# A change to a kernel

A Trainium2 kernel in raw Bass. Each change is traced through the code before it is run; then its result is given, and at the end why.

## The inputs

From the reference program:

~~~python
D_MODEL = 1024
BATCH = 1
SEQ = 512
DEPTH = 1
HEAD_DIM = 64
MIX_WIDTH = D_MODEL
A_WIDTH = D_MODEL // 4
A_HEADS = A_WIDTH // HEAD_DIM
A_DK = HEAD_DIM
A_DV = HEAD_DIM
B_WIDTH = D_MODEL // 2
B_BLOCKS = B_WIDTH // HEAD_DIM
B_CONV = 4
LRU_C = 8.0
C_WIDTH = MIX_WIDTH - A_WIDTH - B_WIDTH
C_HEADS = C_WIDTH // HEAD_DIM
C_DV = HEAD_DIM
C_DK = C_DV // 2
C_GATE_RANK = 16
C_GATE_NORM = 16.0
CHUNK = 64
D_FF = 2688
FFN_CONV = 3
EPS = 1e-6
F_FLOOR = 1e-20
IN_SIZES = (A_HEADS * A_DK, A_HEADS * A_DK, A_HEADS * A_DV, A_HEADS * A_DV,
            B_WIDTH, B_WIDTH,
            C_HEADS * C_DK, C_HEADS * C_DK, C_WIDTH, C_WIDTH, C_GATE_RANK)
IN_SPLITS = tuple(int(s) for s in np.cumsum(IN_SIZES)[:-1])
IN_COLS = int(sum(IN_SIZES))
DEPTH_2 = 2
Q_BLOCK = 128
N_MIXERS = 2
DIFF_HEADS = 8
DIFF_HEAD_DIM = D_MODEL // (2 * DIFF_HEADS)
SB_HEADS = 16
SB_HEAD_DIM = D_MODEL // SB_HEADS
N_GROUPS = 4
EXPERTS_PER_GROUP = 8
N_EXPERTS = N_GROUPS * EXPERTS_PER_GROUP
def setup_inputs(seed=0):
    out = dict(first_inputs(seed))
    for name, value in second_inputs(seed + 1).items():
        if name != "x":
            out[name + "_2"] = value
    return out
def setup_inputs(seed=0):
    import zlib
    import numpy as np
    out = dict(_drawn_inputs(seed))
    spreads = {}
    factors = {'rg_b_a': 4.77,
     'rg_b_x': 3.14,
     'gla_b_gate': 3.288,
     'gla_norm': 2.746,
     'norm1_g_2': 4.777,
     'norm2_g_2': 3.682,
     'diff_lambda_q2_2': 4.326,
     'diff_lambda_k2_2': 8.0,
     'diff_subln_g_2': 6.368,
     'router_group_b_2': 6.657,
     'router_expert_b_2': 7.187,
     'final_norm_g_2': 2.954}
    for name, (base, spread) in spreads.items():
        noise = np.random.default_rng([zlib.crc32(name.encode()), seed]).standard_normal(out[name].shape)
        drawn = base * np.exp(spread * noise) if base else spread * noise
        out[name] = jnp.asarray(drawn.astype(out[name].dtype))
    for name, factor in factors.items():
        out[name] = (out[name] * factor).astype(out[name].dtype)
    return out
~~~

## The kernel

This version passes the check below. Parts that the changes do not touch are left out, as marked.

~~~python
# ... lines 1 to 3 stand in the diff
ALU = mybir.AluOpType
ACT = mybir.ActivationFunctionType
AX_X = mybir.AxisListType.X
F32 = mybir.dt.float32
I32 = mybir.dt.int32
U8 = mybir.dt.uint8
P = 128
T = 512
TT = T // P
# ... lines 13 to 16 left out
HEAD = 64
A_W, B_W, C_W = 256, 512, 256
A_TILES, B_TILES = A_W // P, B_W // P
C_DK = 32
B_TAPS, FFN_TAPS = 4, 3
# ... lines 22 to 26 left out
GATE_NORM = 16.0
LEVELS = (64, 32, 16, 8, 4, 2, 1)
# ... lines 29 to 32 left out
E = GROUPS * PER_GROUP
# ... lines 34 to 36 left out
EXTRA = 2 * T // BLOCK
# ... lines 38 to 55 left out
    def link(self, ins):
        self.after(self.mark(ins))
# ... lines 58 to 64 left out
class Stream:
    def __init__(self, kit, landed):
        self.kit, self.landed, self.pieces, self.count, self.at = kit, landed, [], [0] * RING, []
    def add(self, loads, group, used, used_at):
        slot = len(self.pieces) % RING
        self.count[slot] += 16 * len(loads)
        self.at.append(self.count[slot])
# ... lines 72 to 93 left out
def squares_scalar(act, k, s, tt, x_ready):
    x_ready(act, tt)
    col = slice(tt, tt + 1)
    act.activation(s.xn[:, tt, :], k.x[:, tt, :], ACT.Square, accum_out=s.ss[:, col]).then_inc(s.sems["sq"], 1)
    s.after(act, "var", tt + 1)
    act.activation(s.rt[:, col], s.vr[:, col], ACT.Sqrt).then_inc(s.sems["root"], 1)
def rstd_vector(dve, s, tt):
    col = slice(tt, tt + 1)
    s.after(dve, "sq", tt + 1)
    dve.tensor_scalar(s.vr[:, col], s.ss[:, col], 1.0 / D, EPS, ALU.mult, ALU.add).then_inc(s.sems["var"], 1)
    s.after(dve, "root", tt + 1)
    dve.reciprocal(s.rstd[:, col], s.rt[:, col]).then_inc(s.sems["rstd_set"], 1)
# ... lines 106 to 115 left out
def turned_scalar(act, k, s, tt):
    s.after(act, "turned", tt + 1)
    for c in range(4, KD):
        ins = act.activation(k.hT[:, c, tt * P:(tt + 1) * P], s.banks(tt)[1][:, (c - 4) * P:(c - 3) * P], ACT.Identity,
                             bias=s.shift(c), scale=s.gain(c))
# ... lines 121 to 124 left out
        ins = dve.tensor_scalar(k.hT[:, c, tt * P:(tt + 1) * P], s.banks(tt)[0][:, c * P:(c + 1) * P], s.gain(c), s.shift(c),
                                ALU.mult, ALU.add)
    ins.then_inc(s.sems["hT_dve"], 1)
def hT_ready(eng, s, tiles=TT):
    s.after(eng, "hT_act", tiles)
    s.after(eng, "hT_dve", tiles)
# ... lines 131 to 136 left out
        mm = pe.matmul(out, w[:, c, cols], x[:, c, :], start=(c == 0), stop=(c == chunks - 1))
    return mm
def tokens(pe, out, x, tt, w, chunks=KD):
    for c in range(chunks):
        mm = pe.matmul(out, x[:, c, tt * P:(tt + 1) * P], w[:, c, :], start=(c == 0), stop=(c == chunks - 1))
    return mm
# ... lines 143 to 156 stand in the diff
PREPS = 2 + len(LEVELS)
N_LEVELS = len(LEVELS) + 1
def unit_of(t, kind, i=0, pair=0):
    base = 10 * t
    if kind == "turn":
        return base
    if kind == "state":
        return base + 1
    return base + 2 + (i if t < 2 else 2 * i + pair)
UNITS = unit_of(2, "level", N_LEVELS - 1, 1) + 1
A_UNITS = unit_of(2, "turn")
def tile_units(t):
    pairs = (0,) if t < 2 else (0, 1)
# ... lines 170 to 175 stand in the diff
        self.dk = HEAD if t < 2 else C_DK
        self.heads = P // self.dk
        self.q = k.qA[:, t, :] if t < 2 else k.qC
        self.key = k.keyA[:, t, :] if t < 2 else k.kC
        self.cum = k.lfA[:, t, :] if t < 2 else k.lfC
        self.v = k.VA if t < 2 else k.VC
# ... lines 182 to 185 left out
def main_bank(k, j):
    return k.ps[:, JOB_POSITION[j] % 2, :]
# ... lines 188 to 190 left out
def first_block_tensor(pe, k):
    s = k.s
    def free(j):
        if job_count(j) > 2:
            pe.wait_ge(s.main_emptied, job_count(j) - 2)
    def w_in_job(j):
        free(j)
        bank = main_bank(k, j)
# ... lines 199 to 223 left out
        mm.then_inc(s.main_done, 1)
    def unit(t, kind, i, pair):
        tile = k.tiles[t]
        if kind == "out":
            return out_pair(tile, pair)
        u = unit_of(t, kind, i, pair)
        if u >= 2:
            pe.wait_ge(s.unit_emptied, u - 1)
        a, b = unit_banks(k, u)
        if kind == "turn":
            pe.wait_ge(s.prep_ready, PREPS * t + 1)
            for c in range(TT - 1):
                mm = pe.transpose(a[:, c * P:(c + 1) * P], k.kd[:, c * P:(c + 1) * P], k.ident[:, :])
        elif kind == "state":
            pe.wait_ge(s.unit_emptied, u)
            pe.wait_ge(s.main_emptied, job_count(7 if t < 2 else GATE_JOB - 1))
            for c in range(TT - 1):
                out = a[:, c * P:(c + 1) * P] if t < 2 else (a, b)[c // 2][:, c % 2 * 256:c % 2 * 256 + 256]
                mm = pe.matmul(out, k.kdT[:, c, :], tile.v[:, c, tile.v0:tile.v0 + tile.width], start=True, stop=True)
        else:
            if i < len(LEVELS):
                pe.wait_ge(s.prep_ready, PREPS * t + 3 + i)
                left = right = k.qk[:, i % 2, :]
            else:
                left, right = tile.key, tile.q
            for c in range(TT):
                tok = slice(c * P, (c + 1) * P)
                for n, out in enumerate((a, b)):
                    rows = tile.rows(2 * pair + n)
                    mm = pe.matmul(out[:, tok], left[rows, tok], right[rows, tok], start=True, stop=True)
        mm.then_inc(s.unit_done, 1)
    def out_pair(tile, pair):
        t = tile.t
        u = unit_of(t, "level", N_LEVELS - 1, pair)
        pe.wait_ge(s.unit_emptied, u + 1)
        pe.wait_ge(s.main_emptied, job_count(7 if t < 2 else GATE_JOB - 1))
        if t == 2 and pair == 0:
            pe.wait_ge(s.A_normed, 1)
            pe.wait_ge(s.A_emptied, 2)
        for c in range(TT):
            head = 2 * t if t < 2 else 2 * pair
            col = c % 2 * 256 + head * HEAD
            out = k.ps[:, 2 + c // 2, col:col + P]
# ... lines 267 to 273 left out
        mm.then_inc(s.out_done, 1)
    def turn_outputs(ready):
        pe.wait_ge(ready, 1)
        for f in range(2):
            for tt in range(TT):
                mm = pe.transpose(k.ps[:, 2 + f, tt * P:(tt + 1) * P], k.onorm[:, tt, f * P:(f + 1) * P], k.ident[:, :])
            mm.then_inc(s.out_turned, 1)
    def modulate(a):
        j = ADA_JOB + a
        free(j)
        n = k.ada_piece[a]
        k.stream1.wait(pe, n)
        for c in range(KD):
            g = c % 4
            mm = pe.matmul(main_bank(k, j)[32 * g:32 * g + 32, :], k.cond[:, c, :], k.w(n)[:, c, :],
                           start=(c < 4), stop=(c >= 4), skip_group_check=True)
        mm.then_inc(s.main_done, 1)
# ... lines 291 to 293 left out
    for tt in range(TT):
        if tt + 1 < TT:
            if tt + 1 == TT - 1:
                pe.wait_ge(s.cols_ready, 1)
            turn_tensor(pe, k, first, tt + 1)
        hT_ready(pe, first, tt + 1)
# ... lines 300 to 335 stand in the diff
    pe.wait_ge(s.oT_pool, B_TILES)
    pe.wait_ge(s.unit_emptied, UNITS)
    first, second = k.w_out_piece, k.w_out_piece + 1
    k.stream1.wait(pe, first)
    def project(n, bank, tt, chunks):
        for c in chunks:
            mm = pe.matmul(k.ps[:, bank, :], k.oT[:, c, tt * P:(tt + 1) * P], k.w(n)[:, c, :],
# ... lines 343 to 346 left out
    turn_outputs(s.C_normed)
    pe.wait_ge(s.C_emptied, 2)
    pe.wait_ge(s.main_emptied, JOBS_1)
# ... lines 350 to 355 left out
def first_block_scalar(act, k):
    s = k.s
    items = [("kd", 0), ("q0", 0)] + [("level", i) for i in range(len(LEVELS))]
    def empty(j):
        act.wait_ge(s.main_done, job_count(j))
        bank = main_bank(k, j)
        if j < 2:
            ins = act.copy(k.qA[:, j, :], bank)
        elif j < 4:
            act.activation(k.lfA[:, j - 2, :], bank, ACT.Sigmoid)
            ins = act.activation(k.keyA[:, j - 2, :], bank, ACT.Sigmoid, scale=-1.0)
        elif j < 12:
            ins = act.copy(k.xb[:, j - 8, B_TAPS - 1:], bank)
        elif j < 16:
            ins = act.copy(k.gg[:, j - 12, :], bank)
        elif j == 16:
            ins = act.mul(k.qC, bank, C_DK ** -0.5)
        elif j == 17:
            ins = act.copy(k.kC, bank)
        elif j == 18:
            ins = act.copy(k.lr[:, :], bank[0:RANK, :])
        elif j < GATE_JOB:
            act.copy(k.VC[:, j - 19, 0:256], bank[:, 0:256])
            ins = act.activation(k.VC[:, j - 19, 256:512], bank[:, 256:512], ACT.Silu)
        elif j == GATE_JOB:
            ins = act.activation(k.lfC, bank, ACT.Identity, bias=k.col("gla_b", 0), scale=1.0)
        elif j < ADA_JOB:
            t, g = divmod(j - B_GATE_JOB, 2)
            if g == 0:
                if t == 0:
                    act.wait_ge(s.A_normed, 1)
                ins = act.activation(k.ga[:, t, :], bank, ACT.Sigmoid, bias=k.col("rg_b_a", t), scale=1.0)
            else:
                ins = act.activation(k.xb[:, t, B_TAPS - 1:], bank, ACT.Sigmoid, bias=k.col("rg_b_x", t), scale=1.0)
        else:
            a = j - ADA_JOB
            part, out = k.part[:, a % 2, :], s.row_out[a % 2]
            if a >= 2:
                act.wait_ge(out, 16 * (a // 2))
            act.copy(part, bank).then_inc(s.main_emptied, 1)
            act.wait_ge(s.main_emptied, job_count(j))
            act.dma_start(k.mod_parts[:, a * 512:(a + 1) * 512], part[0:P:32, :]).then_inc(out, 16)
            return
        ins.then_inc(s.main_emptied, 1)
    def prep(t, kind, i):
        tile = k.tiles[t]
        if kind == "q0":
            act.wait_ge(s.cum_ready, t + 1)
            if t == 2:
                act.wait_ge(s.out_done, 1)
            act.activation(k.q0[:, t % 2, :], tile.cum, ACT.Exp).then_inc(s.exp_ready, 1)
            return
        n = (PREPS - 1) * t + (0 if kind == "kd" else 1 + i)
        act.wait_ge(s.arg_ready, n + 1)
        arg = k.arg[:, n % 2, :]
        act.activation(arg, arg, ACT.Exp).then_inc(s.exp_ready, 1)
    def head_norm(ready, m):
        act.wait_ge(s.out_done, ready)
        if m == 1:
            act.wait_ge(s.B_sqrt_used, B_TILES)
        act.activation(k.onorm[:, :, :].rearrange("p t c -> p (t c)"), k.ps[:, 2:4, :].rearrange("p b c -> p (b c)"), ACT.Square).then_inc(s.osq, 1)
        act.wait_ge(s.ovar, m + 1)
        act.activation(k.hrt[:, m, :], k.hvar[:, m, :], ACT.Sqrt).then_inc(s.oroot, 1)
    act.wait_ge(s.cols_ready, 1)
    act.activation(k.sp_e[:, :], k.cols_of("rg_lambda"), ACT.Abs).then_inc(s.par_act, 1)
    act.wait_ge(s.par_act, 1)
    act.activation(k.sp_e[:, :], k.sp_e[:, :], ACT.Exp, scale=-1.0).then_inc(s.par_act, 1)
    act.wait_ge(s.lb_arg, 1)
    act.activation(k.lb_e[:, :], k.lb_e[:, :], ACT.Exp).then_inc(s.par_act, 1)
    act.wait_ge(s.cond_landed, 16)
# ... lines 426 to 478 stand in the diff
        act.copy(k.oT[:, 6 + f, :], k.ps[:, 2 + f, :]).then_inc(s.C_emptied, 1)
def first_block_vector(dve, k, ch):
    s = k.s
    n_units = [0]
    dve.wait_ge(s.cols_ready, 1)
    lb = k.cols_of("lower")
    dve.tensor_tensor(k.lb_e[:, :], lb, lb, ALU.subtract).then_inc(s.lb_arg, 1)
    dve.wait_ge(s.par_act, 3)
# ... lines 487 to 490 left out
    dve.wait_ge(s.par_act, 2)
    ch.link(dve.tensor_scalar(k.sp_x[:, :], k.sp_e[:, :], 2.0, None, ALU.add))
    dve.reciprocal(k.sp_x[:, :], k.sp_x[:, :]).then_inc(s.sp_recip, 1)
    dve.wait_ge(s.par_act, 4)
    dve.tensor_copy(k.cond[:, :, :], k.cvec[:, :].unsqueeze(2).to_broadcast([P, KD, 32])).then_inc(s.cond_ready, 1)
    for t in range(A_TILES):
        dve.wait_ge(s.main_emptied, job_count(2 + t))
# ... lines 498 to 503 left out
        ins = dve.tensor_scalar(f, f, 2.0 ** -60, None, ALU.max)
# ... lines 505 to 509 left out
    dve.wait_ge(s.ln_ready, 1)
    for t in range(A_TILES):
        ch.link(dve.tensor_tensor(k.lfA[:, t, :], k.lfA[:, t, :], k.f2[:, t, :], ALU.add))
    def cumulate(t):
        cum = k.tiles[t].cum
        for c in range(TT):
            part = cum[:, c * P:(c + 1) * P]
            ins = dve.tensor_tensor_scan(part, k.ones[:, :], part, 0.0, ALU.mult, ALU.add)
        ins.then_inc(s.cum_ready, 1)
        dve.wait_ge(s.cum_ready, t + 1)
    def prep(t, kind, i):
        tile = k.tiles[t]
        n = (PREPS - 1) * t + (0 if kind == "kd" else 1 + i)
        p = PREPS * t + {"kd": 0, "q0": 1}.get(kind, 2 + i)
        dve.wait_ge(s.exp_ready, p + 1)
        if kind == "kd":
            if t:
                dve.wait_ge(s.unit_done, unit_of(t - 1, "turn") + 1)
            ins = dve.tensor_tensor(k.kd[:, :], tile.key, k.arg[:, n % 2, :], ALU.mult)
        elif kind == "q0":
            q0 = k.q0[:, t % 2, :]
            ins = dve.tensor_tensor(q0, q0, tile.q, ALU.mult)
        else:
            if i >= 2:
                dve.wait_ge(s.unit_done, unit_of(t, "level", i - 2, 1 if t == 2 else 0) + 1)
            elif t:
                dve.wait_ge(s.unit_done, unit_of(t, "turn"))
            seg = {"l": LEVELS[i], "h": 2}
            out = k.qk[:, i % 2, :].rearrange("p (s h l) -> p s h l", **seg)
            e = k.arg[:, n % 2, :].rearrange("p (s h l) -> p s h l", **seg)
            kk = tile.key.rearrange("p (s h l) -> p s h l", **seg)
            qq = tile.q.rearrange("p (s h l) -> p s h l", **seg)
            dve.tensor_tensor(out[:, :, 0, :], kk[:, :, 0, :], e[:, :, 0, :], ALU.mult)
            ins = dve.tensor_tensor(out[:, :, 1, :], qq[:, :, 1, :], e[:, :, 1, :], ALU.mult)
        ins.then_inc(s.prep_ready, 1)
    def empty(t, kind, i=0, pair=0):
        tile = k.tiles[t]
        u = unit_of(t, kind, i, pair)
        assert u == n_units[0]
        n_units[0] += 1
        dve.wait_ge(s.unit_done, u + 1)
        a, b = unit_banks(k, u)
        if kind == "turn":
            if t:
                dve.wait_ge(s.out_done, t)
            ins = dve.tensor_copy(k.kdT[:, :, :].rearrange("p c d -> p (c d)"), a[:, 0:3 * P])
        elif kind == "state":
# ... lines 557 to 575 left out
        else:
            mask = k.masks[:, i, :].unsqueeze(1).to_broadcast([P, TT, P])
            if i == 0 and pair == 0 and t:
                dve.wait_ge(s.out_done, t)
            if i == 0 and t == 0:
                dve.wait_ge(s.masks_ready, 1)
                dve.wait_ge(s.S_clear, 1)
            if i:
                dve.wait_ge(s.unit_emptied, u if t < 2 else u - 1)
            for n, bank in enumerate((a, b)):
# ... lines 586 to 594 stand in the diff
        prep(t, "q0", 0)
        prep(t, "level", 0)
        prep(t, "level", 1)
        empty(t, "turn")
        empty(t, "state")
        for i in range(N_LEVELS):
            for pair in range(1 if t < 2 else 2):
# ... lines 602 to 610 stand in the diff
        dve.wait_ge(s.B_a, t + 1)
        ch.after(m)
# ... lines 613 to 618 stand in the diff
        dve.tensor_tensor_scan(gi, a, xc, 0.0, ALU.mult, ALU.add).then_inc(s.B_scan, 1)
    def head_norm(m, v, normed):
        dve.wait_ge(s.osq, m + 1)
        sq = k.onorm[:, :, :].rearrange("p t (h d) -> p (t h) d", d=HEAD)
        ch.link(dve.tensor_reduce(k.hss[:, m, :], sq, AX_X, ALU.add))
        dve.tensor_scalar(k.hvar[:, m, :], k.hss[:, m, :], 1.0 / HEAD, EPS, ALU.mult, ALU.add).then_inc(s.ovar, 1)
        dve.wait_ge(s.oroot, m + 1)
        ch.link(dve.reciprocal(k.hrs[:, m, :], k.hrt[:, m, :]))
        ch.link(dve.tensor_tensor(sq, k.ps[:, 2:4, :].rearrange("p b (x d) -> p (b x) d", d=HEAD),
# ... lines 628 to 653 stand in the diff
    dve.wait_ge(s.gains_landed, 16 * 6)
    for tt in range(TT):
        dve.wait_ge(s.w_out_done, tt + 1)
        for half in range(2):
            xs = k.x[:, tt, half * 512:(half + 1) * 512]
            dve.tensor_tensor(xs, xs, k.ps[:, 4 * half + tt, :], ALU.add).then_inc(s.x1_ready, 1)
# ... lines 660 to 664 left out
def first_block_gpsimd(pool, k):
    s = k.s
    ch = Chain(pool, s.pool_chain)
    make_constants(pool, k, ch)
    def prep(t, kind, i):
        tile = k.tiles[t]
        n = (PREPS - 1) * t + (0 if kind == "kd" else 1 + i)
        if n >= 2:
            t2, m = divmod(n - 2, PREPS - 1)
            pool.wait_ge(s.prep_ready, PREPS * t2 + (1 if m == 0 else 2 + m))
        arg = k.arg[:, n % 2, :]
        if kind == "kd":
            pool.wait_ge(s.cum_ready, t + 1)
            c = tile.cum.rearrange("p (c i) -> p c i", c=TT)
            ins = pool.tensor_tensor(arg.rearrange("p (c i) -> p c i", c=TT), c[:, :, P - 1:P].to_broadcast([P, TT, P]), c, ALU.subtract)
        else:
            half = LEVELS[i]
            c = tile.cum.rearrange("p (s h l) -> p s h l", h=2, l=half)
            out = arg.rearrange("p (s h l) -> p s h l", h=2, l=half)
            mid = c[:, :, 0, half - 1:half].to_broadcast([P, T // (2 * half), half])
            pool.tensor_tensor(out[:, :, 0, :], mid, c[:, :, 0, :], ALU.subtract)
            ins = pool.tensor_tensor(out[:, :, 1, :], c[:, :, 1, :], mid, ALU.subtract)
        ins.then_inc(s.arg_ready, 1)
    def gate_gain(v, cols, at):
        pool.wait_ge(s.main_emptied, job_count(at))
        pool.tensor_tensor(v[:, :, 256:512], v[:, :, 256:512], cols.unsqueeze(1).to_broadcast([P, TT, 256]), ALU.mult)\
            .then_inc(s.gw_ready, 1)
    def softplus():
# ... lines 693 to 705 left out
        pool.tensor_scalar(k.sp8n[:, :], y[:, :], -LRU_C, None, ALU.mult).then_inc(s.par_pool, 1)
    softplus()
    pool.wait_ge(s.small_landed, 48)
    pool.wait_ge(s.VA_gated, 1)
    gate_gain(k.VA, k.normw[:, 0:256], 7)
    for t in (0, 1):
        for kind, i in [("kd", 0)] + [("level", i) for i in range(len(LEVELS))]:
            prep(t, kind, i)
# ... lines 714 to 727 stand in the diff
        pool.tensor_tensor(k.oT[:, 2 + t, :], k.xb[:, t, B_TAPS - 1:], k.gg[:, t, :], ALU.mult).then_inc(s.oT_pool, 1)
def gate_tiles(c):
    return range(4 * c, min(4 * c + 4, FT))
FFN_PIECES = (FT + 3) // 4
DOWN_CHUNKS = [(0, 8), (8, 8), (16, 5)]
DOWN_ORDER = [(0, 0), (0, 1), (1, 0), (1, 1), (0, 2), (1, 2)]
def ffn_tensor(pe, k):
    s = k.s
    norm = k.norms[1]
    def project(g, val, tok=slice(0, T)):
# ... lines 738 to 741 left out
    early, late = slice(0, T - P), slice(T - P, T)
# ... lines 743 to 763 left out
    def down(half, r, tt):
        c0, nc_ = DOWN_CHUNKS[r]
        w = k.stream1.view(k.down_piece + DOWN_ORDER.index((half, r)), chunks=nc_)
# ... lines 767 to 770 left out
    for n, (half, r) in enumerate(DOWN_ORDER[:4]):
# ... lines 772 to 782 left out
def ffn_scalar(act, k):
    s = k.s
    def gelu(g):
# ... lines 786 to 788 left out
        act.activation(k.gelu[:, g % 4, :], k.conv[:, g % 2, :], ACT.Gelu_apprx_tanh).then_inc(s.ffn_gelu, 1)
    act.wait_ge(s.ffn_pads, 1)
    for g in range(FT + 1):
        if g < FT:
# ... lines 793 to 795 left out
            act.copy(k.gpad[:, g % 2, FFN_TAPS - 1:], k.ps[:, g % 4, :]).then_inc(s.ffn_gate_out, 1)
        if g:
            gelu(g - 1)
def ffn_vector(dve, k, ch):
    s = k.s
    dve.memset(k.gpad[:, :, 0:FFN_TAPS - 1], 0.0).then_inc(s.ffn_pads, 1)
    for c in range(FFN_PIECES):
        for g in gate_tiles(c):
# ... lines 804 to 807 left out
            ch.link(dve.tensor_scalar(out, src[:, 2:2 + T], k.col("ffn_w", 2 * FT + g), k.col("ffn_b", g), ALU.mult, ALU.add))
            ch.link(dve.scalar_tensor_tensor(out=out, in0=src[:, 0:T], scalar=k.col("ffn_w", g), in1=out,
                                             op0=ALU.mult, op1=ALU.add))
            dve.scalar_tensor_tensor(out=out, in0=src[:, 1:1 + T], scalar=k.col("ffn_w", FT + g), in1=out,
# ... lines 812 to 865 left out
def out_proj_tensor(pe, k, a, m):
    for half in range(2):
        a.stream.wait(pe, a.first_piece + 6 + half)
    for tt in range(TT):
        for half in range(2):
            mm = tokens(pe, k.ps[:, 2 * tt + half, :], k.oT, tt, a.stream.view(a.first_piece + 6 + half))
# ... lines 872 to 901 left out
def diff_tensor(pe, k, a):
    def scores(i):
        h, qt = divmod(i, TT)
# ... lines 905 to 919 left out
    def values(i):
        h, qt = divmod(i, TT)
# ... lines 922 to 945 left out
def diff_scalar(act, k, a):
    slopes = head_slopes()
    for i in range(DIFF_UNITS + 5):
        if i < DIFF_UNITS:
            kw = (i % TT + 1) * P
            act.wait_ge(a.maxed, i + 1)
            for m in range(2):
                buf = k.sm[i % 3][:, m, 0:kw]
                act.activation(buf, buf, ACT.Exp, bias=k.nmax[:, i % 2, m:m + 1], scale=slopes[i // TT],
                               accum_out=k.esum[:, i % 2, m:m + 1]).then_inc(a.exped, 1)
        if 1 <= i <= DIFF_UNITS:
# ... lines 957 to 961 left out
            act.copy(k.aT[:, u % 2, 0:kw], k.ps[:, 4 + u % 2, 0:kw]).then_inc(a.turned_out, 1)
# ... lines 963 to 970 left out
        if i >= 8 and (i - 8) % TT == 0:
            h = (i - 8) // TT
            act.wait_ge(a.head_turned, h + 1)
            act.activation(k.oT[:, h, :], k.ps[:, 6 + h % 2, :], ACT.Copy, scale=k.subln[:, 0:1]).then_inc(a.oT_out, 1)
def diff_vector(dve, k, a, ch):
    slopes = head_slopes()
    def front(i):
        h, qt = divmod(i, TT)
# ... lines 979 to 998 left out
    def head_norm(h):
        sm = k.hsmall
        dve.wait_ge(a.squared, h + 1)
        hd = k.hd[:, :].rearrange("p (t d) -> p t d", t=TT)
        ch.link(dve.tensor_reduce(sm[:, 0, :], hd, AX_X, ALU.add))
        dve.tensor_scalar(sm[:, 1, :], sm[:, 0, :], 1.0 / P, SUBLN_EPS, ALU.mult, ALU.add).then_inc(a.var, 1)
        dve.wait_ge(a.rooted, h + 1)
        ch.link(dve.reciprocal(sm[:, 3, :], sm[:, 2, :]))
        dve.tensor_tensor(hd, k.ps[:, 6 + h % 2, :].rearrange("p (t d) -> p t d", t=TT),
                          sm[:, 3, :].unsqueeze(2).to_broadcast([P, TT, P]), ALU.mult).then_inc(a.head_normed, 1)
    dve.wait_ge(k.s.dist_ready, 1)
    for i in range(DIFF_UNITS + 3):
# ... lines 1011 to 1014 left out
        if i >= 6 and (i - 6) % TT == 0:
            head_norm((i - 6) // TT)
# ... lines 1017 to 1025 left out
def sb_tensor(pe, k, a):
    def scores(p):
        for c, (c0, _, tiles) in enumerate(SB_CHUNKS):
# ... lines 1029 to 1031 left out
            for kt in tiles:
                n = T - kt * P
                for h in range(2):
                    r = slice(h * HEAD, (h + 1) * HEAD)
                    out = k.ps[:, 2 * (i % 2) + h, SB_AT[kt] - c0:SB_AT[kt] - c0 + n]
                    mm = pe.matmul(out, k.k[r, p, kt * P:(kt + 1) * P], k.q[r, p, kt * P:T], start=True, stop=True)
            mm.then_inc(a.scored, 1)
    def sums(p):
        for h in range(2):
# ... lines 1041 to 1045 left out
            for c, (c0, n, _) in enumerate(SB_CHUNKS):
# ... lines 1047 to 1058 left out
    def values(p):
# ... lines 1060 to 1063 left out
        for kt in range(TT):
            for h in range(2):
                col = (2 * p + h) * HEAD
                mm = pe.matmul(k.ps[h * HEAD:(h + 1) * HEAD, 7, kt * P:T], k.v[:, kt, col:col + HEAD],
# ... lines 1068 to 1080 left out
def sb_scalar(act, k, a):
    def out(p):
        act.wait_ge(a.valued, p + 1)
        act.copy(k.oT[:, p, :], k.ps[:, 7, :]).then_inc(a.oT_out, 1)
    for p in range(SB_PAIRS + 1):
        if p >= 3:
            out(p - 3)
        if p < SB_PAIRS:
# ... lines 1089 to 1092 left out
            act.activation(log, k.z[:, p % SB_AHEAD, :, :], ACT.Abs).then_inc(a.steps, 1)
            act.wait_ge(a.steps, 2 * p + 1)
            act.activation(log, log, ACT.Exp, scale=-1.0).then_inc(a.steps, 1)
            act.wait_ge(a.steps, 2 * p + 2)
            for h in range(2):
                act.activation(log[:, h, :], log[:, h, :], ACT.Ln, bias=k.one_col, scale=1.0).then_inc(a.logged, 1)
        if p >= 1:
            for h in range(2):
                z = k.z[:, (p - 1) % SB_AHEAD, h, :]
                act.wait_ge(a.added, 6 * (p - 1) + 3 * h + 3)
                act.activation(z, z, ACT.Exp).then_inc(a.exped, 1)
    for p in range(SB_PAIRS - 2, SB_PAIRS):
        out(p)
def sb_vector(dve, k, a):
    def mask(p):
# ... lines 1108 to 1110 left out
        for c, (c0, n, tiles) in enumerate(SB_CHUNKS):
# ... lines 1112 to 1115 left out
            for kt in tiles:
                at = SB_AT[kt] - c0
                ins = dve.tensor_tensor(z[:, :, c0 + at:c0 + at + P], banks[:, :, at:at + P], far, ALU.add)
                rest = T - (kt + 1) * P
# ... lines 1120 to 1129 left out
    def add(p):
        for h in range(2):
            for c, (c0, n, _) in enumerate(SB_CHUNKS):
# ... lines 1133 to 1170 left out
def router_vector(dve, k, m, ch):
    f = k.route
    def first_of(out, values, top, order, n, scratch):
        ch.link(dve.tensor_tensor(scratch, values, top.to_broadcast([P, TT, n]), ALU.is_equal))
        ch.link(dve.tensor_tensor(scratch, scratch, order.unsqueeze(1).to_broadcast([P, TT, n]), ALU.mult))
# ... lines 1176 to 1197 left out
    ch.link(dve.scalar_tensor_tensor(out=em, in0=f("hot1"), scalar=-1e38, in1=em, op0=ALU.mult, op1=ALU.add))
# ... lines 1199 to 1203 left out
    ch.link(dve.tensor_copy(f("count"), k.ps[:, 2, 0:E]))
    ch.link(dve.tensor_tensor(f("cmp"), f("count").unsqueeze(2).to_broadcast([P, E, 8]),
# ... lines 1206 to 1222 left out
    for n, hot in enumerate(("hot1", "hot2")):
# ... lines 1224 to 1227 left out
    ends = f("end")[0:1, :].unsqueeze(1).to_broadcast([1, EXTRA, E])
    block = k.iota[0:1, 68:68 + EXTRA].unsqueeze(2).to_broadcast([1, EXTRA, E])
    ch.link(dve.tensor_tensor(k.big[0:1, :].rearrange("p (b e) -> p b e", e=E), ends, block, ALU.is_le))
# ... lines 1231 to 1242 left out
def router_scalar(act, k, m):
    act.wait_ge(m.diffs, 1)
    act.activation(k.route("g_exp"), k.route("g_exp"), ACT.Exp).then_inc(m.exps, 1)
    act.wait_ge(m.diffs, 2)
    act.activation(k.route("e2"), k.route("e2"), ACT.Exp).then_inc(m.exps, 1)
# ... lines 1248 to 1250 left out
def moe_sync(sp, k, m, a):
    kinds = ((m.w_gate, m.gate_landed, m.gated), (m.w_up, m.up_landed, m.upped), (m.w_down, m.down_landed, m.downed))
    def weights(kind, b, expert):
        src = kinds[kind][0][bass.ds(expert, 1), :, :].rearrange("a (p k) n -> p (a k n)", p=P)
        sp.dma_start(k.ring[:, 2 * kind + b, :], src).then_inc(kinds[kind][1], 16)
# ... lines 1256 to 1267 left out
    with sp.Fori(0, n - 1) as i:
# ... lines 1269 to 1271 left out
        for kind in range(3):
            sp.wait_ge(kinds[kind][2], i + 2)
            for b in range(2):
                weights(kind, b, experts[b])
    return n, [kind[2] for kind in kinds]
def moe_tensor(pe, k, m):
# ... lines 1278 to 1281 left out
    with pe.Fori(0, n) as i:
# ... lines 1283 to 1289 left out
        for kind, (landed, done) in enumerate(((m.gate_landed, m.gated), (m.up_landed, m.upped))):
            pe.wait_ge(landed, i * 32 + 32)
            for c in range(KD):
                for b, slots in enumerate(halves):
                    w = k.ring[:, 2 * kind + b, :].rearrange("p (k n) -> p k n", k=KD)
                    mm = pe.matmul(k.ps[slots, 2 + kind, :], k.xT[:, c, slots], w[:, c, :],
# ... lines 1296 to 1305 left out
        for half in range(2):
            for c in range(KH):
                for b, slots in enumerate(halves):
# ... lines 1309 to 1312 left out
def moe_scalar(act, k, m):
# ... lines 1314 to 1316 left out
    with act.Fori(0, n) as i:
        act.wait_ge(m.x_turned, i + 2)
        act.wait_ge(m.upped, i + 1)
        for c in range(KD // 2):
            ins = act.activation(k.xT[:, c, :], k.ps[:, 0, c * P:(c + 1) * P], ACT.Identity,
                                 bias=m.norm.shift(c), scale=m.norm.gain(c))
# ... lines 1323 to 1327 left out
        act.copy(k.hTt[:, :, :].rearrange("p c s -> p (c s)"), k.ps[:, 4, :]).then_inc(m.hT_out, 1)
        act.wait_ge(m.downed, i + 2)
        act.wait_ge(m.y_stored, i * 16 + 1)
        act.copy(k.ys[:, 0:512], k.ps[:, 5, :]).then_inc(m.y_act, 1)
# ... lines 1332 to 1366 left out
def combine_scalar(act, k, cb, tt):
    act.wait_ge(cb.gathered[tt], 32)
    y1 = k.yg[:, 2 * tt, :]
    act.activation(y1, y1, ACT.Copy, scale=k.route("w1")[:, tt, :]).then_inc(cb.weighed, 1)
# ... lines 1371 to 1374 left out
    ch.link(dve.scalar_tensor_tensor(out=y1, in0=y2, scalar=k.route("w2")[:, tt, :], in1=y1, op0=ALU.mult, op1=ALU.add))
# ... lines 1376 to 1378 left out
PARAM_ROWS = [("ffn_w", FFN_TAPS * FT), ("ffn_b", FT), ("rg_w", B_TAPS * B_TILES), ("rg_b", B_TILES), ("rg_b_a", B_TILES),
# ... lines 1380 to 1384 left out
def make_constants(pool, k, ch):
# ... lines 1386 to 1393 left out
    pool.memset(k.xb[:, :, 0:B_TAPS - 1], 0.0).then_inc(s.pads_ready, 1)
# ... lines 1395 to 1399 left out
        ch.link(pool.affine_select(out=m, in_=m, compare_op=ALU.is_ge, fill=0.0, base=0,
                                   pattern=[[-2 * half, n], [0, half]], channel_multiplier=1))
        ch.link(pool.affine_select(out=m, in_=m, compare_op=ALU.is_ge, fill=0.0, base=half - 1,
                                   pattern=[[2 * half, n], [0, half]], channel_multiplier=-1))
    ch.link(pool.tensor_copy(k.mask_f[:, N_LEVELS - 1, :], k.ident[:, :]))
    pool.tensor_copy(k.masks[:, :, :], k.mask_f[:, :, :]).then_inc(s.masks_ready, 1)
    it = k.iota_i
    for c0, cn, step, base in ((0, GROUPS, -1, GROUPS), (4, E, -1, E), (36, 8, BLOCK, BLOCK), (44, PAIRS, 2, 0), (68, MAX_BLOCKS, 1, 0)):
        ins = pool.iota(it[:, c0:c0 + cn], pattern=[[step, cn]], base=base, channel_multiplier=0)
    ch.link(ins)
    pool.tensor_copy(k.iota[:, :], it[:, :]).then_inc(s.iota_ready, 1)
# ... lines 1411 to 1416 left out
def value_vector(dve, k, tt):
    s = k.s
    dve.wait_ge(s.main_done, job_count(4 + tt))
    dve.tensor_copy(k.VA[:, tt, :], main_bank(k, 4 + tt)).then_inc(s.main_emptied, 1)
# ... lines 1421 to 1426 left out
def lambda_vector(dve, k):
# ... lines 1428 to 1433 left out
    dve.tensor_scalar(k.subln[:, :], k.col("subln", 0), 1.0 - LAMBDA_INIT, None, ALU.mult).then_inc(s.lam_steps, 1)
def lambda_scalar(act, k):
    s = k.s
    act.wait_ge(s.lam_steps, 2)
    act.activation(k.lexp[:, :], k.lexp[:, :], ACT.Exp).then_inc(s.lam_steps, 1)
# ... lines 1439 to 1442 left out
def modulation_gpsimd(pool, k):
    s = k.s
    for out in s.row_out:
        pool.wait_ge(out, 16 * ADA_PIECES // 2)
# ... lines 1447 to 1469 left out
def distances_gpsimd(pool, k):
    steps = k.s.dist_steps
    pool.iota(k.dist_i, pattern=[[1, T]], base=-(T - P), channel_multiplier=-1).then_inc(steps, 1)
# ... lines 1473 to 1479 left out
    pool.memset(k.dist[0:CHUNK, T - CHUNK:T], F_SLOPE_MASK).then_inc(k.s.dist_ready, 1)
# ... lines 1481 to 1495 left out
    k.hT = sb("hT", [P, KD, T])
    k.oT = k.hT
    arena = sb("arena", [P, ARENA])
    k.ps = ctx.enter_context(nc.psum_tensor("ps", [P, 8, 512], F32))
# ... lines 1500 to 1509 left out
    k.ident, k.ones, k.before = sb("ident", [P, P]), sb("ones", [P, P]), sb("before", [P, P])
    k.masks = sb("masks", [P, N_LEVELS, P], U8)
    k.cols = sb("cols", [P, PARAMS])
    k.col = lambda name, i: k.cols[:, PARAM_AT[name] + i:PARAM_AT[name] + i + 1]
# ... lines 1514 to 1517 left out
    k.one_col = k.ones[:, 0:1]
# ... lines 1519 to 1526 left out
    k.gate_up, k.normw = sb("gate_up", [RANK, P]), sb("normw", [P, 512])
# ... lines 1528 to 1532 left out
    k.kd, k.q0, k.kdT = at(2048, T, base=xbuf), at(2560, 2, T, base=xbuf), at(3584, 3, P, base=xbuf)
    k.f2 = k.qk
    k.qA, k.S_late, k.keyA, k.lfA, k.VA = at(0, 2, T), at(0, 2, T), at(1024, 2, T), at(2048, 2, T), at(3072, TT, 512)
    k.bd = at(1024, 8, P).rearrange("p (g t) c -> p g t c", g=2)
    k.ga = at(3072, B_TILES, T)
    k.qC, k.kC, k.lfC, k.VC = at(5120, T), at(5632, T), at(6144, T), at(6656, TT, 512)
    k.xb, k.xc, k.gg = at(8704, B_TILES, T + B_TAPS - 1), at(10764, B_TILES, T), at(12812, B_TILES, T)
    k.S = at(14860, 2, T)
    k.onorm, k.th, k.part = at(15884, TT, 256), at(15884, 2, T), at(16908, 2, T)
    k.f2c = k.th[:, 0, :]
    k.lr = k.lfC[0:RANK, :]
# ... lines 1544 to 1549 left out
    k.tiles = [Tile(k, t) for t in range(3)]
# ... lines 1551 to 1589 left out
    before = nc.snapshot_sems()
# ... lines 1591 to 1594 left out
def norm_group(nc, k, where, homes, rows):
    norm, row = ({name: nc.alloc_semaphore(name=where + prefix + name) for name in counts} if n else {}
# ... lines 1597 to 1602 left out
def plan_first_block(k, w):
# ... lines 1604 to 1627 left out
    for c in range(FFN_PIECES):
        tiles = gate_tiles(c)
# ... lines 1630 to 1695 left out
def combine_semaphores(nc, l):
    cb = Kit()
    cb.weighed, cb.x_ready = semaphores(nc, f"combine{l}_", "weighed x_ready")
# ... lines 1699 to 1729 left out
def small_loads(sp, k, w):
# ... lines 1731 to 1733 left out
    sp.dma_start(k.gate_up[:, :], w["gla_w_gate_up"][0]).then_inc(s.small_landed, 16)
    sp.dma_start(k.normw[:, 0:256], w["hgrn_norm"].to_broadcast([P, 256])).then_inc(s.small_landed, 16)
    sp.dma_start(k.normw[:, 256:512], w["gla_norm"].to_broadcast([P, 256])).then_inc(s.small_landed, 16)
# ... lines 1737 to 1740 left out
def first_part(nc, k, w):
# ... lines 1742 to 1754 left out
    with nc.Block() as block:
        @block.sync
        def _(sp):
# ... lines 1758 to 1761 left out
            for n in range(k.diff_piece + 8):
# ... lines 1763 to 1767 left out
                if n == k.diff_piece:
                    for out in s.row_out:
                        sp.wait_ge(out, 16 * ADA_PIECES // 2)
# ... lines 1771 to 1778 left out
        def _(pool):
            first_block_gpsimd(pool, k)
            pool.wait_ge(s.prep_ready, 3 * PREPS)
            pool.wait_ge(s.out_done, 4)
# ... lines 1783 to 1796 left out
        def _(act):
# ... lines 1798 to 1832 left out
        def _(pe):
# ... lines 1834 to 1841 left out
        def _(dve):
# ... lines 1843 to 1865 left out
def middle_part(nc, k, w):
    cb = combine_semaphores(nc, 0)
    chain, = semaphores(nc, "middle_", "dve_chain")
    (norm1, norm2), _ = norm_group(nc, k, "middle_", ((k.xn, False), (k.xn, False)), 0)
# ... lines 1870 to 1872 left out
    with nc.Block() as block:
        @block.sync
        def _(sp):
# ... lines 1876 to 1880 left out
        def _(pool):
# ... lines 1882 to 1884 left out
        def _(act):
# ... lines 1886 to 1895 left out
        def _(pe):
# ... lines 1897 to 1903 left out
        def _(dve):
# ... lines 1905 to 1915 left out
def last_part(nc, k, w, out):
    cb = combine_semaphores(nc, 1)
    chain, stored = semaphores(nc, "last_", "dve_chain stored")
    _, (last,) = norm_group(nc, k, "last_", (), 1)
    def x_ready(eng, tt):
        eng.wait_ge(cb.x_ready, tt + 1)
    with nc.Block() as block:
        @block.sync
        def _(sp):
# ... lines 1925 to 1929 left out
        def _(pool):
            combine_gpsimd(pool, k, cb)
        @block.scalar
        def _(act):
# ... lines 1934 to 1937 left out
        def _(dve):
# ... lines 1939 to 1942 left out
def two_block_kernel(nc, w, out):
    with ExitStack() as ctx:
# ... lines 1945 to 1953 left out
        k.stream1, k.stream2 = (Stream(k, [ctx.enter_context(nc.semaphore(f"ring{i}_{n}")) for n in range(RING)]) for i in range(2))
# ... lines 1955 to 2000 left out
~~~

## The check

Each version is built for the chip and then run in the instruction-level simulator with its race detector on. The run must end, and the outputs must be finite and agree with the reference within bounds. A version can fail by a data race, a semaphore race, a deadlock, NaN or inf, wrong values, a read of memory that it has not written, or a refusal by the build. The simulator fills memory that was never written with NaN and refuses most reads of bytes that still belong to an earlier tile. The race detector takes semaphore waits and drains, with what follows from them, as order. Queue order serves between TensorE's matmuls and transposes, except in the row-tile case below; on another engine it does not order a compute instruction's write after an earlier compute instruction's read, whatever the distance. It also counts as data races, when nothing orders them, two engines on one PSUM bank and 32-partition quadrant, reads included; two matmuls from different row tiles of one tiling mode into one bank and quadrant; and two Pool instructions in which different Q7 cores both read or both write the same 16 partitions, the cores being counted from each operand's start partition. A wait on an engine's compute instruction covers its earlier compute instructions. Most reads of SBUF or PSUM bytes last written under another tensor's name are refused, padding included.

## Change 1, to the kernel above

~~~diff
--- before.py
+++ after.py
@@ -1,3 +1,4 @@
+import itertools
 from contextlib import ExitStack, contextmanager
 import concourse.bass as bass
 from concourse import mybir
@@ -143,14 +144,14 @@
 GATE_JOB, B_GATE_JOB, ADA_JOB = 23, 24, 32
 ADA_PIECES = 24
 JOBS_1 = ADA_JOB + ADA_PIECES
-EARLY_JOB = 11
-EARLY_ADA = GATE_JOB - EARLY_JOB
-LATE_JOB = ADA_JOB + EARLY_ADA
+FIRST_JOBS = (4, 5, 6, 7, 0, 1, 2, 3, 16, 17, 18)
+STEPS = ((8, 3), (9, 3), (10, 3), (11, 3), (19, 4), (20, 3), (21, 3), (22, 0), (12, 2), (13, 2), (14, 2), (15, 2))
+B_GATE_STEP = 9
 def job_order():
-    order = [4, 5, 6, 7, 0, 1, 2, 3] + list(range(8, EARLY_JOB))
-    for n in range(EARLY_ADA):
-        order += [EARLY_JOB + n, ADA_JOB + n]
-    return order + list(range(GATE_JOB, ADA_JOB)) + list(range(LATE_JOB, JOBS_1))
+    order = list(FIRST_JOBS)
+    for n, (j, _) in enumerate(STEPS):
+        order += [j] + ([GATE_JOB] if n == 0 else list(range(B_GATE_JOB, ADA_JOB)) if n == B_GATE_STEP else []) + [ADA_JOB + n]
+    return order + list(range(ADA_JOB + len(STEPS), JOBS_1))
 JOB_POSITION = {j: n for n, j in enumerate(job_order())}
 def job_count(j):
     return JOB_POSITION[j] + 1
@@ -170,6 +171,15 @@
     out = [("turn", 0, 0), ("state", 0, 0)]
     out += [("level", i, pair) for i in range(N_LEVELS) for pair in pairs]
     return out + [("out", 0, pair) for pair in pairs]
+def block_units():
+    a, b, c = (tile_units(t) for t in range(3))
+    units = [(0, *u) for u in a[:-1]] + [(1, *b[0]), (0, *a[-1])] + [(1, *u) for u in b[1:]] + [(2, *u) for u in c]
+    return units
+def preps_for(unit):
+    t, kind, i, _ = unit
+    if kind == "level":
+        return PREPS * t + (3 + i if i < N_LEVELS - 2 else PREPS + (t < 2))
+    return PREPS * t + (PREPS + (t < 2) if kind == "out" else 4)
 class Tile:
     def __init__(self, k, t):
         self.t = t
@@ -300,36 +310,38 @@
         w_in_job(4 + tt)
         if tt == 0:
             parameters_tensor(pe, k)
-    for j in list(range(4)) + list(range(8, EARLY_JOB)):
+    for j in FIRST_JOBS[4:]:
         w_in_job(j)
     pe.wait_ge(s.cond_ready, 1)
-    todo = [(t, *u) for t in (0, 1) for u in tile_units(t)]
-    for j in range(EARLY_JOB, GATE_JOB):
+    def gate_job():
+        free(GATE_JOB)
+        pe.wait_ge(s.main_emptied, job_count(18))
+        pe.wait_ge(s.small_landed, 48)
+        pe.matmul(main_bank(k, GATE_JOB), k.gate_up[:, :], k.lr[:, :], start=True, stop=True).then_inc(s.main_done, 1)
+    def recurrence_gates():
+        pe.wait_ge(s.bd_landed, 16 * 4)
+        for t in range(B_TILES):
+            for g in range(2):
+                j = B_GATE_JOB + 2 * t + g
+                free(j)
+                pe.wait_ge(s.conv_ready, t + 1)
+                pe.matmul(main_bank(k, j), k.bd[:, g, t, :], k.xc[:, t, :], start=True, stop=True).then_inc(s.main_done, 1)
+    todo = block_units()
+    for n, (j, count) in enumerate(STEPS):
         w_in_job(j)
-        for u in todo[:2]:
+        if n == B_GATE_STEP - 1:
+            turn_outputs(s.A_normed)
+        for u in todo[:count]:
             unit(*u)
-        todo = todo[2:]
-        modulate(j - EARLY_JOB)
-    for u in todo:
-        unit(*u)
-    free(GATE_JOB)
-    pe.wait_ge(s.main_emptied, job_count(18))
-    pe.wait_ge(s.small_landed, 48)
-    pe.matmul(main_bank(k, GATE_JOB), k.gate_up[:, :], k.lr[:, :], start=True, stop=True).then_inc(s.main_done, 1)
-    turn_outputs(s.A_normed)
-    pe.wait_ge(s.bd_landed, 16 * 4)
-    for t in range(B_TILES):
-        for g in range(2):
-            j = B_GATE_JOB + 2 * t + g
-            free(j)
-            pe.wait_ge(s.conv_ready, t + 1)
-            pe.matmul(main_bank(k, j), k.bd[:, g, t, :], k.xc[:, t, :], start=True, stop=True).then_inc(s.main_done, 1)
-    todo = [(2, *u) for u in tile_units(2)]
-    for a in range(EARLY_ADA, ADA_PIECES):
+        todo = todo[count:]
+        if n == 0:
+            gate_job()
+        if n == B_GATE_STEP:
+            recurrence_gates()
+        modulate(n)
+    for a in range(len(STEPS), ADA_PIECES):
+        unit(*todo.pop(0))
         modulate(a)
-        for u in todo[:2]:
-            unit(*u)
-        todo = todo[2:]
     for u in todo:
         unit(*u)
     pe.wait_ge(s.A_emptied, 2)
@@ -426,53 +438,71 @@
     act.activation(k.cvec[:, :], k.cvec[:, :], ACT.Silu).then_inc(s.par_act, 1)
     act.wait_ge(s.main_emptied, job_count(7))
     act.activation(k.VA[:, :, 256:512], k.VA[:, :, 256:512], ACT.Silu).then_inc(s.VA_gated, 1)
-    for j in (0, 1, 2, 3, 8):
+    for j in (0, 1, 2, 3, 16):
         empty(j)
     act.wait_ge(s.f_ready, 1)
     act.activation(k.lfA[:, :, :], k.lfA[:, :, :], ACT.Ln)
     act.activation(k.f2[:, :, :], k.f2[:, :, :], ACT.Ln).then_inc(s.ln_ready, 1)
+    empty(17)
     lambda_scalar(act, k)
-    todo = [(t, *it) for t in (0, 1) for it in items]
-    for j in range(9, GATE_JOB):
-        empty(j)
-        while todo and (PREPS * 2 - len(todo)) // 2 <= j - EARLY_JOB + (len(todo) > PREPS):
+    units, todo = block_units(), [(t, *it) for t in range(3) for it in items]
+    ends = list(itertools.accumulate(count for _, count in STEPS))
+    def preps_until(last):
+        need = max(preps_for(u) for u in units[:last])
+        while todo and 3 * PREPS - len(todo) < need:
             prep(*todo.pop(0))
-        if j >= EARLY_JOB:
-            empty(ADA_JOB + j - EARLY_JOB)
-    head_norm(2, 0)
-    empty(GATE_JOB)
-    for f in range(2):
-        act.wait_ge(s.out_turned, f + 1)
-        act.copy(k.oT[:, f, :], k.ps[:, 2 + f, :]).then_inc(s.A_emptied, 1)
-    act.wait_ge(s.main_emptied, job_count(GATE_JOB))
-    act.activation(k.f2c, k.lfC, ACT.Abs).then_inc(s.par_act, 1)
-    act.wait_ge(s.par_act, 5)
-    act.activation(k.f2c, k.f2c, ACT.Exp, scale=-1.0).then_inc(s.par_act, 1)
-    act.wait_ge(s.par_act, 6)
-    act.activation(k.f2c, k.f2c, ACT.Ln, bias=k.one_col, scale=1.0).then_inc(s.ln_ready, 1)
-    for j in range(B_GATE_JOB, ADA_JOB):
-        empty(j)
-    for t in range(B_TILES):
-        act.activation(k.gg[:, t, :], k.gg[:, t, :], ACT.Gelu_apprx_tanh).then_inc(s.gelu_ready, 1)
-    todo = [(2, *it) for it in items]
-    prep(*todo.pop(0))
-    prep(*todo.pop(0))
-    for n in range(2 * (ADA_PIECES - EARLY_ADA)):
-        if n % 2 == 0:
-            empty(LATE_JOB + n // 2)
-        if todo:
-            prep(*todo.pop(0))
-        t, step = divmod(n - 7, 3)
-        if 0 <= t < B_TILES and step == 0:
-            act.wait_ge(s.par_pool, 1)
+    def decay_gate():
+        act.wait_ge(s.main_emptied, job_count(GATE_JOB))
+        act.activation(k.f2c, k.lfC, ACT.Abs).then_inc(s.par_act, 1)
+        act.wait_ge(s.par_act, 5)
+        act.activation(k.f2c, k.f2c, ACT.Exp, scale=-1.0).then_inc(s.par_act, 1)
+        act.wait_ge(s.par_act, 6)
+        act.activation(k.f2c, k.f2c, ACT.Ln, bias=k.one_col, scale=1.0).then_inc(s.ln_ready, 1)
+    def decays(tiles):
+        act.wait_ge(s.par_pool, 1)
+        for t in tiles:
             if t >= 2:
                 act.wait_ge(s.B_sqrt_used, t - 1)
             act.activation(k.th[:, t % 2, :], k.ga[:, t, :], ACT.Tanh, scale=k.sp8[:, t:t + 1]).then_inc(s.B_tanh, 1)
             act.wait_ge(s.B_tanh, t + 1)
             act.activation(k.ga[:, t, :], k.ga[:, t, :], ACT.Exp, scale=k.sp8n[:, t:t + 1]).then_inc(s.B_a, 1)
-        if 0 <= t < B_TILES and step == 1:
+    def roots(tiles):
+        for t in tiles:
             act.wait_ge(s.B_square, t + 1)
             act.activation(k.th[:, t % 2, :], k.th[:, t % 2, :], ACT.Sqrt).then_inc(s.B_sqrt, 1)
+    empty(18)
+    preps_until(ends[0])
+    for n, (j, _) in enumerate(STEPS):
+        empty(j)
+        preps_until(ends[min(n + 1, len(STEPS) - 1)])
+        if n == 0:
+            empty(GATE_JOB)
+        if n == 1:
+            decay_gate()
+        if n == B_GATE_STEP - 2:
+            head_norm(2, 0)
+        if n == B_GATE_STEP - 1:
+            for f in range(2):
+                act.wait_ge(s.out_turned, f + 1)
+                act.copy(k.oT[:, f, :], k.ps[:, 2 + f, :]).then_inc(s.A_emptied, 1)
+        if n == B_GATE_STEP:
+            for b in range(B_GATE_JOB, ADA_JOB):
+                empty(b)
+        empty(ADA_JOB + n)
+    decays((0, 1))
+    for n, a in enumerate(range(len(STEPS), ADA_PIECES)):
+        if todo:
+            prep(*todo.pop(0))
+        empty(ADA_JOB + a)
+        if n == 0:
+            roots((0, 1))
+        if n == 2:
+            for t in range(B_TILES):
+                act.activation(k.gg[:, t, :], k.gg[:, t, :], ACT.Gelu_apprx_tanh).then_inc(s.gelu_ready, 1)
+        if n == 5:
+            decays((2, 3))
+        if n == 8:
+            roots((2, 3))
     head_norm(4, 1)
     for f in range(2):
         act.wait_ge(s.out_turned, 3 + f)
@@ -586,9 +616,22 @@
                 sc = k.scores(t, 2 * pair + n)
                 ins = dve.copy_predicated(sc.rearrange("p (c i) -> p c i", c=TT), mask, bank.rearrange("p (c i) -> p c i", c=TT))
         ins.then_inc(s.unit_emptied, 1)
+    def convolve(t):
+        dve.wait_ge(s.main_emptied, job_count(8 + t))
+        dve.wait_ge(s.pads_ready, 1)
+        out = k.xc[:, t, :]
+        ch.link(dve.tensor_scalar(out, k.xb[:, t, 3:3 + T], k.col("rg_w", 3 * B_TILES + t), k.col("rg_b", t), ALU.mult, ALU.add))
+        for tap in range(B_TAPS - 1):
+            ins = dve.scalar_tensor_tensor(out=out, in0=k.xb[:, t, tap:tap + T], scalar=k.col("rg_w", tap * B_TILES + t),
+                                           in1=out, op0=ALU.mult, op1=ALU.add)
+            if tap < B_TAPS - 2:
+                ch.link(ins)
+        ins.then_inc(s.conv_ready, 1)
+    def decay_gate():
+        dve.wait_ge(s.ln_ready, 2)
+        ch.link(dve.tensor_scalar(k.lfC, k.lfC, 0.0, 1.0 / GATE_NORM, ALU.min, ALU.mult))
+        ch.link(dve.scalar_tensor_tensor(out=k.lfC, in0=k.f2c, scalar=-1.0 / GATE_NORM, in1=k.lfC, op0=ALU.mult, op1=ALU.add))
     def attend(t):
-        cumulate(t)
-        prep(t, "kd", 0)
         dve.wait_ge(s.exp_ready, PREPS * t + 2)
         ends = k.q0[:, t % 2, :].rearrange("p (c i) -> p c i", c=TT)[:, :, P - 1]
         ch.link(dve.tensor_copy(k.eL[:, :], ends))
@@ -602,9 +645,21 @@
                 empty(t, "level", i, pair)
             if i + 2 < len(LEVELS):
                 prep(t, "level", i + 2)
-            if t == 2 and i in (2, 4, 5, 7):
-                recur((2, 4, 5, 7).index(i))
-    def recur(t):
+            if t < 2 and i == 4:
+                if t:
+                    decay_gate()
+                cumulate(t + 1)
+            if t < 2 and i == 6:
+                prep(t + 1, "kd", 0)
+            if t == 1 and i % 2 == 0:
+                convolve(i // 2)
+            if t == 2 and i in (2, 5):
+                for b in ((0, 1) if i == 2 else (2, 3)):
+                    squares(b)
+            if t == 2 and i in (4, 7):
+                for b in ((0, 1) if i == 4 else (2, 3)):
+                    recur(b)
+    def squares(t):
         gi, a, th, xc = k.xb[:, t, B_TAPS - 1:], k.ga[:, t, :], k.th[:, t % 2, :], k.xc[:, t, :]
         dve.wait_ge(s.main_emptied, job_count(B_GATE_JOB + 2 * t + 1))
         m = ch.mark(dve.tensor_tensor(xc, gi, xc, ALU.mult))
@@ -613,6 +668,8 @@
         ch.link(dve.tensor_tensor(gi, a, a, ALU.mult))
         ch.link(dve.scalar_tensor_tensor(out=th, in0=gi, scalar=1.0, in1=th, op0=ALU.add, op1=ALU.mult))
         dve.tensor_scalar(th, th, 0.0, None, ALU.max).then_inc(s.B_square, 1)
+    def recur(t):
+        gi, a, th, xc = k.xb[:, t, B_TAPS - 1:], k.ga[:, t, :], k.th[:, t % 2, :], k.xc[:, t, :]
         dve.wait_ge(s.B_sqrt, t + 1)
         dve.tensor_tensor(xc, xc, th, ALU.mult).then_inc(s.B_sqrt_used, 1)
         dve.wait_ge(s.B_sqrt_used, t + 1)
@@ -628,26 +685,12 @@
                                   k.hrs[:, m, :].unsqueeze(2).to_broadcast([P, 16, HEAD]), ALU.mult))
         dve.wait_ge(s.gw_ready, m + 1)
         dve.tensor_tensor(k.onorm[:, :, :], k.onorm[:, :, :], v[:, :, 256:512], ALU.mult).then_inc(normed, 1)
+    cumulate(0)
+    prep(0, "kd", 0)
     attend(0)
     attend(1)
     head_norm(0, k.VA, s.A_normed)
-    for t in range(B_TILES):
-        dve.wait_ge(s.main_emptied, job_count(8 + t))
-        dve.wait_ge(s.pads_ready, 1)
-        out = k.xc[:, t, :]
-        ch.link(dve.tensor_scalar(out, k.xb[:, t, 3:3 + T], k.col("rg_w", 3 * B_TILES + t), k.col("rg_b", t), ALU.mult, ALU.add))
-        for tap in range(B_TAPS - 1):
-            ins = dve.scalar_tensor_tensor(out=out, in0=k.xb[:, t, tap:tap + T], scalar=k.col("rg_w", tap * B_TILES + t),
-                                           in1=out, op0=ALU.mult, op1=ALU.add)
-            if tap < B_TAPS - 2:
-                ch.link(ins)
-        ins.then_inc(s.conv_ready, 1)
-    dve.wait_ge(s.ln_ready, 2)
-    ch.link(dve.tensor_scalar(k.lfC, k.lfC, 0.0, 1.0 / GATE_NORM, ALU.min, ALU.mult))
-    ch.link(dve.scalar_tensor_tensor(out=k.lfC, in0=k.f2c, scalar=-1.0 / GATE_NORM, in1=k.lfC, op0=ALU.mult, op1=ALU.add))
-    dve.wait_ge(s.out_done, 2)
-    dve.wait_ge(s.unit_done, A_UNITS)
-    ch.link(dve.memset(k.S_late[:, :, :], 0.0))
+    dve.wait_ge(s.bd_clear, 2)
     attend(2)
     head_norm(1, k.VC, s.C_normed)
     dve.wait_ge(s.x_again, 16)
@@ -714,14 +757,15 @@
     pool.wait_ge(s.unit_done, A_UNITS)
     pool.wait_ge(s.prep_ready, 2 * PREPS)
     pool.memset(k.bd[:, :, :, :], 0.0).then_inc(s.bd_clear, 1)
-    pool.wait_ge(s.bd_clear, 1)
+    pool.memset(k.S_late[:, :, :], 0.0).then_inc(s.bd_clear, 1)
+    pool.wait_ge(s.bd_clear, 2)
     for g, w in enumerate((k.rg_w_a, k.rg_w_x)):
         for b in range(2):
             rows = slice(b * HEAD, (b + 1) * HEAD)
             pool.dma_start(k.bd[rows, g, :, rows], w[0].rearrange("(t b) i j -> b i t j", b=2)[b]).then_inc(s.bd_landed, 16)
-    gate_gain(k.VC, k.normw[:, 256:512], GATE_JOB - 1)
     for kind, i in [("kd", 0)] + [("level", i) for i in range(len(LEVELS))]:
         prep(2, kind, i)
+    gate_gain(k.VC, k.normw[:, 256:512], GATE_JOB - 1)
     for t in range(B_TILES):
         pool.wait_ge(s.B_scan, t + 1)
         pool.wait_ge(s.gelu_ready, t + 1)
~~~

### Trace

1. Hunks in diff order.
 - Import: `itertools` added.
 - Job order: `EARLY_*`/`LATE_JOB` go; `FIRST_JOBS`, `STEPS`, `B_GATE_STEP = 9` set the order of main banks 0 and 1 and the counts of `main_done`/`main_emptied`.
 - `block_units`, `preps_for`: the unit list of all three tiles and the exps each unit needs.
 - TensorE: projections, units, `gate_job`, `recurrence_gates`, `turn_outputs(s.A_normed)` (banks 2, 3) and `modulate` interleaved over 12 steps.
 - ScalarE: the same interleaving; the copies into `k.oT[:, f, :]` move to step 8; `decays` and `roots` split out.
 - VectorE: `convolve`, `decay_gate`, `cumulate(t + 1)`, `prep(t + 1, "kd", 0)` inside `attend`; `recur` split into `squares` and `recur`; the `S_late` memset and its waits removed, `bd_clear >= 2` added.
 - Pool: `S_late` memset, `bd_clear` reaching 2, `gate_gain` of `VC` after the tile 2 preps.

2. Positions of jobs. `FIRST_JOBS` fills 0..10. Then 8 is 11, GATE 12, ADA0 13; 9 is 14, ADA1 15; 22 is 26, ADA7 27; 12 is 28, ADA8 29; 13 is 30, the eight B gates 31..38, ADA9 39; 14 is 40, ADA10 41; 15 is 42, ADA11 43; ADA12.. 44..55. TensorE issues per step `w_in_job(j)`, units, gates, `modulate(n)`; ScalarE empties `j`, GATE or B gates, then `ADA_JOB + n`. Both follow this order, so the counts agree.

3. Unit indices. Tile 0 is 0..9, (1,turn) 10, (0,out) 11, tile 1 state 12, levels 13..20, out 21, tile 2 from 22. The ends of `STEPS` are 3, 6, 9, 12, 16, 19, 22, 22, 24, 26, 28, 30.

4. Does the first trip hang? ScalarE needs 4 preps for units 0..2 (kd, q0, level 0, level 1). VectorE does exactly these before `empty(t, "turn")`, so `state`, waiting `unit_emptied` 1, is released. At step n ScalarE preps for step n+1 before emptying ADA n. TensorE needs only job j_n emptied for the next `w_in_job`, and its units come before `modulate(n + 1)`. No cycle there.

5. Does the handover to tile 2 hang? VectorE in `attend(1)`, i = 6, waits `exp_ready` 19. That exp needs Pool's kd argument, which follows `pool.wait_ge(s.unit_done, A_UNITS)` with 20. Unit 19 (level 7) waits only for `unit_emptied` 18, which is level 5's emptying, already done; no out of tile 1 is required. ScalarE blocks on it at n = 5, when TensorE can already reach step 6. Pool also needs `prep_ready` 18, given at i = 4, and `cum_ready` 3, given at i = 4 after `ln_ready` 2 from ScalarE's n = 1. It closes.

6. Is `(1,turn)` before `(0,out)` safe? It waits `unit_emptied` 9 and `prep_ready` 10; VectorE's `prep(1, "kd", 0)` comes at i = 6 of `attend(0)`, after all nine preps of tile 0. `kd` is rewritten after `unit_done` 1. VectorE's emptying of the turn waits `out_done` 1, and out needs `unit_emptied` 10, which VectorE reaches at the end of `attend(0)`. It closes.

7. Who may still use the bytes of `S_late` when Pool clears them? They are `qA`'s. Level 7 of tile 1 reads `tile.q` and is covered by `unit_done` 20; VectorE's reads of `qA` are covered by `prep_ready` 18. VectorE then waits `bd_clear` 2, and both increments come from Pool. The printed lines close this one; the body of out is left out.

8. `f2c` shares `th[:, 0, :]` with `onorm`. ScalarE writes it at n = 1 and VectorE reads it at i = 4 of `attend(1)`; the Square into `onorm` waits `out_done` 2, later than `unit_emptied` 20. Later `th` is written in `decays` after `out_turned` 2. `lr` in `lfC` is read by the GATE matmul before ScalarE, on `main_done`, overwrites it. Closed.

9. `ga` lies on `VA`; the B gates empty only after `act.wait_ge(s.A_normed, 1)`. Each B gate matmul waits `conv_ready`, so `xb` is overwritten after its convolution. Closed.

10. The moved copies: at n = 8 ScalarE runs `act.copy(k.oT[:, f, :], k.ps[:, 2 + f, :])` for f = 0, 1. The allocation says `k.oT = k.hT`. So chunks 0 and 1 of the normalised input are overwritten. Are the input projections over by then? Before the change this copy came after job 22, the last projection. Now `STEPS` ends `(12, 2), (13, 2), (14, 2), (15, 2)`, steps 8..11, so jobs 13, 14 and 15 follow the copies in program structure. The operand line of `w_in_job` is left out, but TensorE guards these jobs with `hT_ready` and they contract over the `KD` chunks of the input projection, whose transposed input is `k.hT`.

11. Is job 13 at least ordered against the copy? ScalarE: `empty(12)` (count 29), wait `out_turned`, two copies, then `empty(ADA8)` (count 30). TensorE at step 8: job 12, `turn_outputs`, tile 2's turn and state, `modulate(8)` with `free` at 28, then job 13 with `free` at 31 - 2 = 29. Count 29 is job 12's emptying, before the copies. The units wait on `prep_ready`, `unit_emptied` and count 27; none needs ScalarE beyond the copies. Job 13's read of `hT` chunks 0 and 1 therefore stands against the ScalarE write with nothing between them: the engines run independently unless a semaphore joins them, as the Trainium skill's architecture page states. Stream waits concern weights; the hidden ones add no printed order after the copy.

12. Job 14 needs count 39, past ADA8's emptying, so it is ordered after the copies and reads A's outputs as input. That makes `gg` wrong too. The unordered access of job 13 comes earlier.

13. Remaining places: `th` slots in `decays((2, 3))` wait `B_sqrt_used`; `gelu` on `gg` follows jobs 12..15; `gate_gain` of `VC` waits for job 22. Nothing further appears. Ranking: the unordered pair, TensorE reading `hT` in job 13 and ScalarE writing `oT[:, 0:2, :]`, exists on every schedule and comes first; wrong values in jobs 14 and 15 follow. The forecast is a data race.

Verdict before the run: it fails with a data race (chance of passing: 5 in 100).

### Result

The version failed with a data race.

~~~text
RaceCondition: Single-core race (core 0)
READ(hT) without proper synchronization with prior op WRITE(hT) which is Activation instruction #111, but this READ is only synchronized with Activation instructions through #110.
Prior Instruction I-801 : ACT TensorCopy wait:S[out_turned]>=1 out=[dt.float32@hT_set:[[4096, 128], [1, 512]]] in=[dt.float32@ps_set+1024:[[4096, 128], [1, 512]]]  update:S[A_emptied]++1
Current Instruction I-2079 :  PE Matmult wait:S[main_emptied]>=29 out=[dt.float32@ps_set:[[4096, 128], [1, 512]]] in=[dt.float32@hT_set:[[4096, 128], [1, 512]], dt.float32@ring_set+4224:[[24576, 128], [1, 128]]] start_tensor_calc=True stop_tensor_calc=False tile_size=(128, 128) tile_position=(0, 0) 
~~~

## Trying a fix

Steps 10 and 11 found it: I-801 is the copy into `k.oT[:, f, :]`, I-2079 job 13's matmul behind count 29. The copies must follow `empty(15)`, still before `decays`. Separately, `roots((0, 1))` at late n = 0 precedes level 4's exp, which VectorE needs before `squares(0)`.

~~~diff
--- before.py
+++ after.py
@@ -482,5 +482,5 @@
         if n == B_GATE_STEP - 2:
             head_norm(2, 0)
-        if n == B_GATE_STEP - 1:
+        if n == len(STEPS) - 1:
             for f in range(2):
                 act.wait_ge(s.out_turned, f + 1)
@@ -495,5 +495,5 @@
             prep(*todo.pop(0))
         empty(ADA_JOB + a)
-        if n == 0:
+        if n == 1:
             roots((0, 1))
         if n == 2:
~~~

`empty(15)` waits for the last projection's `main_done`, so both copies follow every read of `hT`; banks 2 and 3 wait for `A_emptied` only at tile 2's out. The second edit closes a hidden deadlock: 24 exps are given at late n = 0, VectorE wants `exp_ready` 25 before `squares(0)`, and n = 1 supplies it. Left-out arena aliases, touched earlier by `convolve`, remain the main risk. Chance of passing: 80 in 100.

The patched version passed the check.

The passing run bears out moving the copies behind `empty(15)`: all projections then end before the overwrite, so the race is cured, not hidden. The `roots` hunk was never run alone, so its deadlock rests on the printed lines, and the patched version was not run on a chip. "only at tile 2's out" is false: `pe.wait_ge(s.A_emptied, 2)` also stands after TensorE's last units. The copies' overlap with later projections is given up.

## Why change 1 failed

The rule that decides the case is the check's: two engines' accesses to the same bytes, one of them a write, need a semaphore order. Before the change, TensorE issued `turn_outputs` after the last projection, and the copies waited on `out_turned`, so that wait also covered every projection's read.

The deadlock at `roots((0, 1))`, which the run did not reach, follows another rule: an engine must not wait on a count whose producer needs a later instruction of that same engine.

A chip is harmed too. The architecture page leaves the engines unordered without a semaphore, and job 14 starts after the copies and likely reads overwritten input (not run).

The trace in hindsight. The forecast was right, by the real cause. Steps 10 and 11 decided it.

Step 4 is false in "TensorE needs only job j_n emptied for the next `w_in_job`". Job 9 (count 15) needs 13, GATE's emptying, and job 14 (count 41) needs 39, the last B gate's; step 12 has that count. No cycle follows from that.

Step 10 rested on the left-out operand of `w_in_job`; the message settles it with `hT_set` as the matmul's input. The second fault of step 12, overwritten input for jobs 14 and 15, is absent from the patched version.

Step 13 is false in "Nothing further appears". After the twelve steps ScalarE has issued 23 exps (level 2 of tile 2 is the last), and the first trip of the late loop adds one before `roots((0, 1))` waits for `B_square`. VectorE raises `B_square` in `squares`, at i = 2 of `attend(2)`, only after `prep(2, "level", 4)`. By the printed lines the two engines would wait for each other (not run: the race was reported first). In the patched version the second trip's prep comes before `roots((0, 1))`.

To carry over. When a reordering moves a write into an aliased buffer, or moves readers past it, list every remaining reader of the old contents and check that the write waits, directly or through other waits, for each of them to finish. A reader whose own wait comes after the write, as job 14's does, is ordered but reads the new contents.
